# Sliding-window attention: heads processed in pairs on the two halves of the array rows, with matching changes to output grouping, normalisation and task admission

A Trainium2 kernel in Tile, reviewed for correctness before it was run.

## The reference

~~~python
import jax
import jax.numpy as jnp
from jax import lax
import numpy as np
D_MODEL = 2048
BATCH = 1
SEQ = 256
DEPTH = 2
MLSTM_HEADS = 4
MLSTM_V_DIM = D_MODEL // (2 * MLSTM_HEADS)
MLSTM_QK_DIM = MLSTM_V_DIM // 2
MLSTM_CHUNK = 64
CONV_WIDTH = 4
HEAD_DIM = 64
ATTN_HEADS = D_MODEL // (2 * HEAD_DIM)
KV_HEADS = 4
WINDOW = 128
ATTN_BLOCK = WINDOW
D_FF = 4 * D_MODEL
NORM_EPS = 1e-6
N_MOD = 6
MLSTM_QK_W = MLSTM_HEADS * MLSTM_QK_DIM
MLSTM_V_W = MLSTM_HEADS * MLSTM_V_DIM
ATTN_Q_W = ATTN_HEADS * HEAD_DIM
ATTN_KV_W = KV_HEADS * HEAD_DIM
D_MIX = MLSTM_V_W + ATTN_Q_W
IN_SIZES = (MLSTM_QK_W, MLSTM_QK_W, MLSTM_V_W, MLSTM_V_W, MLSTM_HEADS, MLSTM_HEADS, ATTN_Q_W, ATTN_KV_W, ATTN_KV_W)
D_IN = sum(IN_SIZES)
kernel_name = 'hymba_mlstm_swa_sink_alibi_sandwich_adaln'
def rms_norm(x, g):
    xf = x.astype(jnp.float32)
    y = xf * lax.rsqrt(jnp.mean(xf * xf, axis=-1, keepdims=True) + NORM_EPS)
    return (y * g.astype(jnp.float32)).astype(x.dtype)
def causal_depthwise_conv(x, w, b):
    y = lax.conv_general_dilated(
        x, w[:, None, :].astype(x.dtype), window_strides=(1,),
        padding=((CONV_WIDTH - 1, 0),), dimension_numbers=('NWC', 'WIO', 'NWC'),
        feature_group_count=x.shape[-1])
    return y + b.astype(x.dtype)
def mlstm_chunkwise(q, k, v, i_pre, f_pre):
    B, S, H, Dk = q.shape
    Dv = v.shape[-1]
    L = MLSTM_CHUNK
    NC = S // L
    q = q.reshape(B, NC, L, H, Dk) * (Dk ** -0.5)
    k = k.reshape(B, NC, L, H, Dk)
    v = v.reshape(B, NC, L, H, Dv)
    ig = i_pre.reshape(B, NC, L, H)
    b = jnp.cumsum(jax.nn.log_sigmoid(f_pre).reshape(B, NC, L, H), axis=2)
    b_end = b[:, :, -1]
    a = b_end[:, :, None] - b + ig
    m_loc = jnp.max(a, axis=2)
    kw = k * jnp.exp(a - m_loc[:, :, None])[..., None]
    C_loc = jnp.einsum('bclhk,bclhv->bchkv', kw, v)
    n_loc = jnp.sum(kw, axis=2)
    def step(carry, inp):
        C, n, m = carry
        be, ml, Cl, nl = inp
        m_new = jnp.maximum(be + m, ml)
        s_prev = jnp.exp(be + m - m_new)
        s_loc = jnp.exp(ml - m_new)
        C_new = s_prev[..., None, None] * C + s_loc[..., None, None] * Cl
        n_new = s_prev[..., None] * n + s_loc[..., None] * nl
        return (C_new, n_new, m_new), (C, n, m)
    init = (jnp.zeros((B, H, Dk, Dv), q.dtype), jnp.zeros((B, H, Dk), q.dtype), jnp.zeros((B, H), q.dtype))
    xs = tuple(jnp.moveaxis(t, 1, 0) for t in (b_end, m_loc, C_loc, n_loc))
    _, (C_prev, n_prev, m_prev) = lax.scan(step, init, xs)
    C_prev = jnp.moveaxis(C_prev, 0, 1)
    n_prev = jnp.moveaxis(n_prev, 0, 1)
    m_prev = jnp.moveaxis(m_prev, 0, 1)
    causal = jnp.tril(jnp.ones((L, L), dtype=bool))
    Dlog = b[:, :, :, None, :] - b[:, :, None, :, :] + ig[:, :, None, :, :]
    Dlog = jnp.where(causal[None, None, :, :, None], Dlog, -jnp.inf)
    inter = b + m_prev[:, :, None, :]
    m_t = jnp.maximum(inter, jnp.max(Dlog, axis=3))
    Pqk = jnp.exp(Dlog - m_t[:, :, :, None, :]) * jnp.einsum('bcthd,bcshd->bctsh', q, k)
    s_inter = jnp.exp(inter - m_t)
    num = (jnp.einsum('bctsh,bcshv->bcthv', Pqk, v)
           + s_inter[..., None] * jnp.einsum('bcthd,bchdv->bcthv', q, C_prev))
    den = jnp.sum(Pqk, axis=3) + s_inter * jnp.einsum('bcthd,bchd->bcth', q, n_prev)
    h = num / jnp.maximum(jnp.abs(den), jnp.exp(-m_t))[..., None]
    return h.reshape(B, S, H, Dv)
def sliding_window_sink_attention(q, k, v, sinks):
    B, S, Hq, Dh = q.shape
    Hkv = k.shape[2]
    G = Hq // Hkv
    T = ATTN_BLOCK
    NB = S // T
    f32 = jnp.float32
    qb = q.astype(f32).reshape(B, NB, T, Hkv, G, Dh) * (Dh ** -0.5)
    def banded(t):
        tb = t.astype(f32).reshape(B, NB, T, Hkv, Dh)
        prev = jnp.pad(tb, ((0, 0), (1, 0), (0, 0), (0, 0), (0, 0)))[:, :-1]
        return jnp.concatenate([prev, tb], axis=2)
    kb, vb = banded(k), banded(v)
    scores = jnp.einsum('bnqhgd,bnkhd->bnhgqk', qb, kb)
    r = jnp.arange(T)[:, None]
    u = jnp.arange(2 * T)[None, :]
    dist = r + T - u
    key_pos = jnp.arange(NB)[:, None] * T + jnp.arange(2 * T)[None, :] - T
    valid = ((dist >= 0) & (dist < WINDOW))[None] & (key_pos >= 0)[:, None, :]
    slopes = jnp.exp2(-8.0 * (jnp.arange(Hq, dtype=f32) + 1.0) / Hq).reshape(Hkv, G)
    alibi = -slopes[:, :, None, None] * dist.astype(f32)
    scores = jnp.where(valid[None, :, None, None], scores + alibi[None, None], -jnp.inf)
    sink = sinks.astype(f32).reshape(Hkv, G)[None, None, :, :, None, None]
    m = jnp.maximum(jnp.max(scores, axis=-1, keepdims=True), sink)
    p = jnp.exp(scores - m)
    probs = p / (jnp.sum(p, axis=-1, keepdims=True) + jnp.exp(sink - m))
    out = jnp.einsum('bnhgqk,bnkhd->bnqhgd', probs, vb)
    return out.reshape(B, S, Hq, Dh)
def token_mixer(h, w_in, conv_w, conv_b, b_i, b_f, g_mlstm_head, g_attn_out, attn_sinks, w_out):
    B, S, _ = h.shape
    f32 = jnp.float32
    proj = h @ w_in
    offs = [int(o) for o in np.cumsum(IN_SIZES)[:-1]]
    q_m, k_m, v_m, o_m, i_pre, f_pre, q_a, k_a, v_a = jnp.split(proj, offs, axis=-1)
    qk = jax.nn.silu(causal_depthwise_conv(jnp.concatenate([q_m, k_m], axis=-1), conv_w, conv_b))
    q_m, k_m = jnp.split(qk, 2, axis=-1)
    hm = mlstm_chunkwise(
        q_m.reshape(B, S, MLSTM_HEADS, MLSTM_QK_DIM).astype(f32),
        k_m.reshape(B, S, MLSTM_HEADS, MLSTM_QK_DIM).astype(f32),
        v_m.reshape(B, S, MLSTM_HEADS, MLSTM_V_DIM).astype(f32),
        (i_pre + b_i).astype(f32), (f_pre + b_f).astype(f32))
    hm = rms_norm(hm, g_mlstm_head) * jax.nn.sigmoid(o_m.reshape(B, S, MLSTM_HEADS, MLSTM_V_DIM).astype(f32))
    hm = hm.reshape(B, S, MLSTM_V_W).astype(h.dtype)
    ha = sliding_window_sink_attention(
        q_a.reshape(B, S, ATTN_HEADS, HEAD_DIM),
        k_a.reshape(B, S, KV_HEADS, HEAD_DIM),
        v_a.reshape(B, S, KV_HEADS, HEAD_DIM), attn_sinks)
    ha = rms_norm(ha.reshape(B, S, ATTN_Q_W), g_attn_out).astype(h.dtype)
    return jnp.concatenate([hm, ha], axis=-1) @ w_out
def squared_relu_mlp(h, w_up, w_down):
    return jnp.square(jax.nn.relu(h @ w_up)) @ w_down
def setup_inputs(seed: int = 0) -> dict:
    key = jax.random.key(seed)
    ks = jax.random.split(key, 24)
    nrm = jax.random.normal
    L = DEPTH
    def gain(k, shape):
        return 1.0 + 0.05 * nrm(k, shape, jnp.float32)
    return {
        'x': nrm(ks[0], (BATCH, SEQ, D_MODEL), jnp.float32),
        'c': nrm(ks[1], (BATCH, D_MODEL), jnp.float32),
        'w_ada': 0.5 * D_MODEL ** -0.5 * nrm(ks[2], (L, D_MODEL, N_MOD * D_MODEL), jnp.float32),
        'b_ada': 0.02 * nrm(ks[3], (L, N_MOD * D_MODEL), jnp.float32),
        'g_pre_mix': gain(ks[4], (L, D_MODEL)),
        'g_post_mix': gain(ks[5], (L, D_MODEL)),
        'g_pre_mlp': gain(ks[6], (L, D_MODEL)),
        'g_post_mlp': gain(ks[7], (L, D_MODEL)),
        'w_in': D_MODEL ** -0.5 * nrm(ks[8], (L, D_MODEL, D_IN), jnp.float32),
        'conv_w': CONV_WIDTH ** -0.5 * nrm(ks[9], (L, CONV_WIDTH, 2 * MLSTM_QK_W), jnp.float32),
        'conv_b': 0.02 * nrm(ks[10], (L, 2 * MLSTM_QK_W), jnp.float32),
        'b_i': 0.1 * nrm(ks[11], (L, MLSTM_HEADS), jnp.float32),
        'b_f': jnp.linspace(3.0, 6.0, MLSTM_HEADS, dtype=jnp.float32)[None, :] + 0.1 * nrm(ks[12], (L, MLSTM_HEADS), jnp.float32),
        'g_mlstm_head': gain(ks[13], (L, MLSTM_HEADS, MLSTM_V_DIM)),
        'g_attn_out': gain(ks[14], (L, ATTN_Q_W)),
        'attn_sinks': 0.5 * nrm(ks[15], (L, ATTN_HEADS), jnp.float32),
        'w_out': D_MIX ** -0.5 * nrm(ks[16], (L, D_MIX, D_MODEL), jnp.float32),
        'w_up': D_MODEL ** -0.5 * nrm(ks[17], (L, D_MODEL, D_FF), jnp.float32),
        'w_down': D_FF ** -0.5 * nrm(ks[18], (L, D_FF, D_MODEL), jnp.float32),
    }
def reference(x, c, w_ada, b_ada, g_pre_mix, g_post_mix, g_pre_mlp, g_post_mlp, w_in, conv_w, conv_b,
              b_i, b_f, g_mlstm_head, g_attn_out, attn_sinks, w_out, w_up, w_down):
    c_act = jax.nn.silu(c)
    for l in range(DEPTH):
        mod = c_act @ w_ada[l] + b_ada[l]
        shift_a, scale_a, gate_a, shift_m, scale_m, gate_m = [m[:, None, :] for m in jnp.split(mod, N_MOD, axis=-1)]
        h = rms_norm(x, g_pre_mix[l]) * (1.0 + scale_a) + shift_a
        y = token_mixer(h, w_in[l], conv_w[l], conv_b[l], b_i[l], b_f[l], g_mlstm_head[l],
                        g_attn_out[l], attn_sinks[l], w_out[l])
        x = x + gate_a * rms_norm(y, g_post_mix[l])
        h = rms_norm(x, g_pre_mlp[l]) * (1.0 + scale_m) + shift_m
        y = squared_relu_mlp(h, w_up[l], w_down[l])
        x = x + gate_m * rms_norm(y, g_post_mlp[l])
    return x
_drawn_inputs = setup_inputs
def setup_inputs(seed=0):
    import zlib
    import numpy as np
    out = dict(_drawn_inputs(seed))
    spreads = {}
    factors = {'g_post_mlp': 2.854,
     'conv_b': 8.0,
     'b_i': 64.0,
     'g_mlstm_head': 21.615,
     'g_attn_out': 11.638,
     'g_post_mix': 2.751,
     'attn_sinks': 3.57}
    for name, (base, spread) in spreads.items():
        noise = np.random.default_rng([zlib.crc32(name.encode()), seed]).standard_normal(out[name].shape)
        drawn = base * np.exp(spread * noise) if base else spread * noise
        out[name] = jnp.asarray(drawn.astype(out[name].dtype))
    for name, factor in factors.items():
        out[name] = (out[name] * factor).astype(out[name].dtype)
    return out
~~~

## The kernel before

This version passed the check below.

Parts that the change does not touch are left out, as marked.

~~~python
from contextlib import ExitStack, nullcontext
import concourse.bass as bass
import concourse.tile as tile
from concourse import mybir
from concourse._compat import with_exitstack
F32 = mybir.dt.float32
F32R = mybir.dt.float32r
BF16 = mybir.dt.bfloat16
I32 = mybir.dt.int32
AF = mybir.ActivationFunctionType
ALU = mybir.AluOpType
AX = mybir.AxisListType
PSUM = bass.MemoryType.PSUM
P = 128
D = 2048
KT = D // P
S = 256
DEPTH = 2
EPS = 1e-6
NH = 4
DK = 128
DV = 256
BIG = 1e30
NL = 234
O_GPM, O_GPL, O_CW, O_CB, O_GM, O_GA, O_SK, O_BI = 0, 16, 32, 64, 72, 80, 88, 104
O_BA, O_GQM, O_GQL = 106, 202, 218
NCOL = DEPTH * NL
K_ID, K_DIST, K_CAUS = 0, 128, 512
NCONST = 640
@with_exitstack
def hymba_kernel(ctx: ExitStack, tc: tile.TileContext, x_d, c_d, cols_d, cons_d, wada_d,
                 wst_d, wsu_d, win_d, wg_d, wout_d, wup_d, wdn_d, out_d):
    nc = tc.nc
    V, A, T, G = nc.vector, nc.scalar, nc.tensor, nc.gpsimd
    def pool(name, bufs=1, **kw):
        return ctx.enter_context(tc.tile_pool(name=name, bufs=bufs, **kw))
# ... lines 37 to 50 left out
    x = xp.tile([P, 2, D], F32, name="x")
    cols = cp.tile([P, NCOL], F32, name="cols")
    cons = cp.tile([P, NCONST], F32, name="cons")
    cact = cp.tile([P, D], F32, name="cact")
    zrow = cp.tile([4, P], F32, name="zrow")
    orow = cp.tile([4, P], F32, name="orow")
# ... lines 57 to 61 left out
    YW = 2 * (DV + 1)
    CH = [slice(c * 512, (c + 1) * 512) for c in range(4)]
    TK = [slice(0, P), slice(P, S)]
    def ytile(name):
        return yp.tile([P, YW], F32, tag="y", name=name)[:, 0:512]
    def square_sum(src, acc, name, **kw):
        jk = jkp.tile([P, 512], BF16, tag="jk", name=name)
# ... lines 69 to 73 left out
    def rsqrt(ssq, n_over, n, name):
        v, y, t = [smp.tile([P, n], F32, tag=f"rs_{a}", name=f"{name}_{a}") for a in "vyt"]
# ... lines 76 to 87 left out
    SHA, SCA, GTA, SHM, SCM, GTM = range(6)
    plan = []
    def halves(kind, l, u, src):
        return [("w", [((kind, l, u), 8 * i)], src[i]) for i in range(2)]
    def ada_items(l, vs, j0=0, j1=KT // 2):
        return [("a", l, v, jp) for jp in range(j0, j1) for v in vs]
    def weave(ws, *segments):
# ... lines 95 to 103 left out
    FIRST = (UV0, UKV, UQ0, UQ1)
    NUP = (4, 2)
    LAST = (0, 1, 2, 3)
# ... lines 107 to 147 left out
    LA, RING, AHEAD = 2, 4, 5
    raws, splits = {}, {}
    st = {"load": 0, "split": 0, "mm": 0}
    modc = [colp.tile([P, 6, KT], F32, name=f"modc{l}") for l in range(DEPTH)]
    modn = {}
    def load_to(n):
        while st["load"] <= min(n, len(loads) - 1):
            k = st["load"]
            raw = rawp.tile([P, 2048], F32, tag="raw", name=f"raw{k}")
# ... lines 157 to 161 left out
    def ada_op():
# ... lines 163 to 177 left out
        if gate:
            V.tensor_tensor(m, m, lcol(l, O_GQM if v == GTA else O_GQL, KT), ALU.mult)
    def ada_until(l, *vs, n=KT):
        while any(modn.get((l, v), 0) < n for v in vs):
            ada_op()
    def split():
# ... lines 184 to 189 left out
        hi = hip.tile([P, 2, 512], F32R, tag="whi", name=f"whi{s}")
        lo = lop.tile([P, 2, 512], F32R, tag="wlo", name=f"wlo{s}")
# ... lines 192 to 199 left out
    def prefill(n=LA):
        while st["split"] < min(st["mm"] + n, len(subs)):
            split()
    def take():
# ... lines 204 to 206 left out
    class Task:
        def __init__(self, gen):
            self.gen, self.done = gen, False
            tasks.append(self)
        def advance(self):
            try:
                next(self.gen)
            except StopIteration:
                self.done = True
                tasks.remove(self)
        def finish(self):
            n = 0
            while not self.done:
                n += 1
                assert n < 500
# ... lines 222 to 226 left out
    def side():
        for t in list(tasks):
            if not t.done:
                t.advance()
    def xalloc(name):
        live["x"] += 1
        assert live["x"] <= 4, name
        return ps_x.tile([P, 512], F32, tag="x", name=name)
    def xdone(n=1):
        live["x"] -= n
    class Unit:
        def __init__(self, name, unit, nk, act, body, spare=False):
            self.unit, self.nk, self.act, self.body, self.spare = unit, nk, act, body, spare
            self.started = [False, False]
            if spare:
                self.ps = [xalloc(f"{name}_{b}") for b in range(2)]
            else:
                self.ps = [ps_mm.tile([P, 512], F32, tag="mm", name=f"{name}_{b}") for b in range(2)]
# ... lines 245 to 264 left out
        def run(self):
            self.slabs(self.nk // 2)
            return self.ps
        def products(self, o, b, pairs, kt):
            last = kt == self.nk - 1
            for i, (a, w) in enumerate(pairs):
                T.matmul(o, a, w, start=not self.started[b], stop=last and i == 2, skip_group_check=True)
                self.started[b] = True
    def body_xs(u, xh, xl, wh, wl, kt, toks=(0, 1)):
        for tok in toks:
            h, l_ = xh[:, TK[tok]], xl[:, TK[tok]]
            u.products(u.ps[tok], tok, ((h, wh), (l_, wh), (h, wl)), kt)
    def body_ws(u, xh, xl, wh, wl, kt):
        for j in range(4):
            cs = slice(j * P, (j + 1) * P)
            u.products(u.ps[j // 2][:, (j % 2) * S:(j % 2) * S + S], j // 2,
                       ((wh[:, cs], xh), (wh[:, cs], xl), (wl[:, cs], xh)), kt)
    def body_mix(u, xh, xl, wh, wl, kt):
        for j in range(2):
            cs = slice(j * P, (j + 1) * P)
            u.products(u.ps[0][:, j * S:j * S + S], 0, ((wh[:, cs], xh), (wh[:, cs], xl), (wl[:, cs], xh)), kt)
        for tok in range(2):
            h, l_ = xh[:, TK[tok]], xl[:, TK[tok]]
            u.products(u.ps[1][:, tok * S:tok * S + S], 1,
                       ((h, wh[:, 256:512]), (l_, wh[:, 256:512]), (h, wl[:, 256:512])), kt)
# ... lines 290 to 292 left out
    def gate_rows(l, v):
        while modn.get((l, v), 0) < KT or live["x"] > 3:
            yield
        ps = xalloc(f"psg{l}_{v}")
        T.transpose(ps[0:KT, 0:P], modc[l][:, v, :], ident)
        row = smp.tile([P, 4, P], F32, tag="hf", bufs=2, name=f"grow{l}_{v}")[0:KT, 0, :]
        V.tensor_copy(row, ps[0:KT, 0:P])
        xdone()
        dr = drp.tile([KT, P], F32, tag="gdr", name=f"gdr{l}_{v}")
        nc.sync.dma_start(dr, row)
        gp = gpp.tile([P, D], F32, tag="gp", name=f"gp{l}_{v}")
        nc.sync.dma_start(gp, dr.rearrange("a b -> (a b)").partition_broadcast(P))
        gps[l, v] = gp
    class PreNorm:
        def __init__(self, tag, l, vsc, vsh, yg=None, ssy=None):
            self.tag, self.l, self.vsc, self.vsh, self.yg, self.ssy = tag, l, vsc, vsh, yg, ssy
            self.xn, self.groups = {}, {}
        def update(self, tok, store=False):
            if self.yg is None:
                return
            tot = smp.tile([P, 1], F32, tag="ssq1", name=f"sst{self.tag}_{tok}")
            V.tensor_reduce(tot, self.ssy[:, tok, :], AX.X, ALU.add)
            r = rsqrt(tot, D, 1, f"rp{self.tag}_{tok}")
            for c in range(4):
                xc = x[:, tok, CH[c]]
                V.scalar_tensor_tensor(xc, self.yg[c][tok], r, xc, ALU.mult, ALU.add)
                if store:
                    nc.sync.dma_start(out_d[tok, :, CH[c]], xc)
        def norm(self, tok):
            self.update(tok)
            tag = self.tag
            sq = smp.tile([P, 4], F32, tag="ssq4", name=f"sq{tag}_{tok}")
            for c in range(4):
                last_sq = square_sum(x[:, tok, CH[c]], sq[:, c:c + 1], f"jk{tag}_{tok}_{c}")
            ssq = smp.tile([P, 1], F32, tag="ssq1", name=f"ssq{tag}_{tok}")
            V.tensor_reduce(ssq, sq, AX.X, ALU.add)
            r = rsqrt(ssq, D, 1, f"rn{tag}_{tok}")
            for c in range(4):
                o = self.xn[c, tok] = ytile(f"xn{tag}_{c}_{tok}")
                if c % 2:
                    A.activation(o, x[:, tok, CH[c]], AF.Copy, scale=r)
                else:
                    last_xn = V.tensor_scalar(o, x[:, tok, CH[c]], r, None, ALU.mult).ins
            return last_sq, last_xn
        def group(self, g, tok):
            tag, l = self.tag, self.l
            ada_until(l, self.vsc, self.vsh, n=4 * g + 4)
            if g not in self.groups:
                self.groups[g] = [htp.tile([P, 4, S], F32R, tag=f"ht{a}", name=f"ht{a}{tag}_{g}") for a in "hl"]
            hh, hl = [t[:, :, TK[tok]] for t in self.groups[g]]
            ps = xalloc(f"pst{tag}_{g}_{tok}")
            for k in range(4):
                T.transpose(ps[:, k * P:(k + 1) * P], self.xn[g, tok][:, k * P:(k + 1) * P], ident)
            hf = smp.tile([P, 4, P], F32, tag="hf", bufs=2, name=f"hf{tag}_{g}_{tok}")
            for k in range(4):
                kt = 4 * g + k
                gc, sc = [modc[l][:, v, kt:kt + 1] for v in (self.vsc, self.vsh)]
                pk = ps[:, k * P:(k + 1) * P]
                A.activation(hf[:, k, :], pk, AF.Identity, bias=sc, scale=gc)
            xdone()
            A.activation(hh, hf, AF.Copy)
            V.tensor_tensor(hl, hf, hh.bitcast(F32), ALU.subtract)
        def turn_in(self, xnT, tok, g0=0):
            for g in range(g0, 4):
                ps = xalloc(f"pst{self.tag}_{g}_{tok}")
                for k in range(4):
                    T.transpose(ps[:, k * P:(k + 1) * P], self.xn[g, tok][:, k * P:(k + 1) * P], ident)
                o = xnT[g][:, :, TK[tok]]
                p4 = ps.rearrange("p (k t) -> p k t", k=4)
                if g % 2:
                    A.activation(o, p4, AF.Copy)
                else:
                    V.tensor_copy(o, p4)
                xdone()
        def modulate(self, e, xnT, hfp):
            tag, l, g = self.tag, self.l, e // 2
            ada_until(l, self.vsc, self.vsh, n=2 * e + 2)
            if g not in self.groups:
                self.groups[g] = [htp.tile([P, 4, S], F32R, tag=f"ht{a}", name=f"ht{a}{tag}_{g}") for a in "hl"]
            hh, hl = [t[:, 2 * (e % 2):2 * (e % 2) + 2, :] for t in self.groups[g]]
            hf = hfp.tile([P, 2, S], F32, tag="r", name=f"hfs{tag}_{e}")
            for k in range(2):
# ... lines 375 to 377 left out
                if k % 2:
                    A.activation(hf[:, k, :], src, AF.Identity, bias=sc, scale=gc)
                else:
                    V.tensor_scalar(hf[:, k, :], src, gc, sc, ALU.mult, ALU.add)
            A.activation(hh, hf, AF.Copy)
            V.tensor_tensor(hl, hf, hh.bitcast(F32), ALU.subtract)
        def __call__(self, kt):
            hh, hl = self.groups[kt // 4]
            return hh[:, kt % 4, :], hl[:, kt % 4, :]
    def turn(last_mm, evac, nrm, make, staged=None):
        def mid():
# ... lines 389 to 397 left out
        units = [make[0]()]
        units[0].slabs_by_token(lambda: None)
        hold.update(hi=None, lo=None)
        if staged:
            order, wide, small, done = staged
            xnT = {g: wide.tile([P, 4, S], F32, tag="sl", name=f"xnT{nrm.tag}_{g}") for g in (2, 3)}
            for tok in range(2):
                nrm.turn_in(xnT, tok, 2)
            for m in make[1:]:
                units.append(m())
                units[-1].slabs(4)
            for e in range(4, 8):
                nrm.modulate(e, xnT, small)
                for u in order:
                    units[u].slabs(1)
                    if e == 7 and u < 3:
                        done(u, units[u])
            return units
        for m in make[1:]:
            units.append(m())
            units[-1].slabs(4)
        for g in (2, 3):
# ... lines 420 to 422 left out
    crow = gpp.tile([P, D], F32, tag="gp", name="crow")[0:1, :]
# ... lines 424 to 428 left out
    for c in range(4):
        ps = xalloc(f"psc{c}")
        T.matmul(ps, orow[0:1, :], crow[:, CH[c]], start=True, stop=True)
        sg = ytile(f"sgc{c}")
        A.activation(sg, ps, AF.Sigmoid)
        V.tensor_tensor(cact[:, CH[c]], ps, sg, ALU.mult)
        xdone()
    hT = PreNorm("a0", 0, SCA, SHA)
    starts = []
    for l in range(DEPTH):
        L = str(l)
        def unit(u, body, nm, spare=False):
            return Unit(f"{nm}{L}", ("in", l, u), KT, hT, body, spare)
        if l == 0:
            with tc.tile_pool(name="start", bufs=1) as stp, tc.tile_pool(name="start2", bufs=2) as stp2:
                xnT = [stp.tile([P, 4, S], F32, name=f"xnT{g}") for g in range(4)]
                for tok in range(2):
                    hT.norm(tok)
                    hT.turn_in(xnT, tok)
                first = [unit(UV0, body_xs, "vm0"), unit(UKV, body_mix, "kva"),
                         unit(UQ0, body_ws, "qa0", True), unit(UQ1, body_ws, "qa1", True)]
                for e in range(8):
                    hT.modulate(e, xnT, stp2)
                    for u in first:
                        u.slabs(1)
        gate_a = Task(gate_rows(l, GTA))
        mix = ExitStack()
        qkp = mix.enter_context(tc.tile_pool(name="qk" + L, bufs=3))
        vp = mix.enter_context(tc.tile_pool(name="v" + L, bufs=1))
        tp = mix.enter_context(tc.tile_pool(name="tmp" + L, bufs=2))
        fl = {}
        def walloc(name, count=1):
            live["w"] += count
            assert live["w"] <= 7, name
            return tp.tile([P, 384], F32, tag="w", bufs=7, name=name)
        def talloc(name):
            live["t"] += 1
            assert live["t"] <= 3, name
            return tp.tile([P, 2, S], F32, tag="t2k", bufs=3, name=name)
        ha = {}
        kaT = vp.tile([P, 2, S], F32, name=f"kaT{L}")
        vat = vp.tile([P, 2, S], F32, name=f"vat{L}")
        ssa = smp.tile([P, 2, 4], F32, tag="ssa", name=f"ssa{L}")
        mx, nm, sm, es = [vp.tile([P, 16, 2], F32, name=f"{n}{L}") for n in ("mx", "nm", "sm", "es")]
        sk = lcol(l, O_SK, 16)
        def evac_kv(ps):
            A.activation(kaT, pair(ps[0]), AF.Copy)
            A.activation(vat, pair(ps[1]), AF.Copy)
            fl["kv"] = True
            yield
        def evac_qa(un, u):
            live["q"] += 1
            qa = qkp.tile([P, 4, S], F32, tag="qk", name=f"qa{L}_{u}")
            for b in range(2):
                A.activation(qa[:, 2 * b:2 * b + 2, :], pair(un.ps[b]), AF.Copy, scale=0.125)
            if un.spare:
                xdone(2)
            fl["qa", u] = qa
            yield
        def swa_head(h, po):
            u, hh = h // 8, h % 8
            base, j = 64 * (hh // 4), hh % 4
            qt = fl["qa", u][base:base + 64, j, :]
            kt_ = kaT[base:base + 64, u, :]
            live["w"] += 1
            pss = xalloc(f"pss{L}_{h}")
            T.matmul(pss[:, 0:P], qt[:, TK[0]], kt_[:, TK[0]], start=True, stop=True)
            T.matmul(pss[:, P:3 * P], qt[:, TK[1]], kt_, start=True, stop=True)
            yield
            s = walloc(f"s{L}_{h}", 0)
            V.scalar_tensor_tensor(s, dist, -(2.0 ** (-8.0 * (h + 1) / 16.0)), pss[:, 0:384],
                                   ALU.mult, ALU.add)
            xdone()
            V.tensor_reduce(mx[:, h, 0:1], s[:, 0:P], AX.X, ALU.max)
            V.tensor_reduce(mx[:, h, 1:2], s[:, P:384], AX.X, ALU.max)
            V.tensor_scalar(nm[:, h, :], mx[:, h, :], sk[:, h:h + 1], -1.0, ALU.max, ALU.mult)
            yield
            A.activation(s[:, 0:P], s[:, 0:P], AF.Exp, bias=nm[:, h, 0:1], accum_out=sm[:, h, 0:1])
            A.activation(s[:, P:384], s[:, P:384], AF.Exp, bias=nm[:, h, 1:2], accum_out=sm[:, h, 1:2])
            yield
            while live["x"] > 3:
                yield
            pt = xalloc(f"pt{L}_{h}")
            for b in range(3):
                T.transpose(pt[:, b * P:(b + 1) * P], s[:, b * P:(b + 1) * P], ident)
            yield
            sT = walloc(f"sT{L}_{h}", 0)
            A.activation(sT, pt[:, 0:384], AF.Copy)
            xdone()
            yield
            vs = slice((h // 4) * 64, (h // 4) * 64 + 64)
            c0 = (h % 4) * 64
            o0, o1 = po[:, c0:c0 + 64], po[:, 256 + c0:256 + c0 + 64]
            T.matmul(o0, sT[:, 0:P], vat[:, 0, vs], start=True, stop=True)
            T.matmul(o1, sT[:, P:2 * P], vat[:, 0, vs], start=True, stop=False)
            T.matmul(o1, sT[:, 2 * P:3 * P], vat[:, 1, vs], start=False, stop=True)
            live["w"] -= 1
        def swa_out(g, po):
            hs = slice(4 * g, 4 * g + 4)
            for b in range(2):
                V.tensor_tensor(es[:, hs, b], nm[:, hs, b], sk[:, hs], ALU.add)
            A.activation(es[:, hs, :], es[:, hs, :], AF.Exp)
            V.tensor_tensor(sm[:, hs, :], sm[:, hs, :], es[:, hs, :], ALU.add)
            V.reciprocal(sm[:, hs, :], sm[:, hs, :])
            yield
            o0 = (g % 2) * 256
            for b in range(2):
                if g % 2 == 0:
                    ha[g // 2, b] = ytile(f"ha{L}_{g // 2}_{b}")
                o = ha[g // 2, b][:, o0:o0 + 256]
                V.tensor_tensor(o.rearrange("p (h d) -> p h d", h=4),
                                po[:, b * 256:b * 256 + 256].rearrange("p (h d) -> p h d", h=4),
                                sm[:, hs, b:b + 1].broadcast_to([P, 4, 64]), ALU.mult)
            xdone()
            yield
            for b in range(2):
                square_sum(ha[g // 2, b][:, o0:o0 + 256], ssa[:, b, g:g + 1], f"jka{L}_{g}_{b}")
            yield
        def swa():
            while ("qa", 0) not in fl or "kv" not in fl:
                yield
            fly, nxt, outs, po = [], 0, [], None
            while nxt < 16 or fly or outs:
                for f in list(fly):
                    try:
                        next(f[0])
                    except StopIteration:
                        fly.remove(f)
                        live["q"] -= f[1] % 8 == 7
                        if f[1] % 4 == 3:
                            outs.append(swa_out(f[1] // 4, f[2]))
                            po = None
                for o in list(outs):
                    try:
                        next(o)
                    except StopIteration:
                        outs.remove(o)
                ok = nxt < 16 and len(fly) < 4 and ("qa", nxt // 8) in fl
                if ok and nxt % 4 == 0:
                    ok = po is None and live["x"] <= 1
                    if ok:
                        po = xalloc(f"po{L}_{nxt // 4}")
                if ok and live["x"] <= 3 and live["w"] <= 6 and po is not None:
                    f = (swa_head(nxt, po), nxt, po)
                    next(f[0])
                    fly.append(f)
                    nxt += 1
                yield
            sst = smp.tile([P, 2], F32, tag="ssq2", name=f"ssat{L}")
            V.tensor_reduce(sst, ssa, AX.X, ALU.add)
            ra = rsqrt(sst, 1024, 2, f"ra{L}")
            yield
            for u in range(2):
                for b in range(2):
                    V.tensor_scalar(ha[u, b], ha[u, b], ra[:, b:b + 1], None, ALU.mult)
                yield
            fl["swa"] = True
        def conv_silu(ps, u, out_scale):
            while live["q"] > 2:
                yield
            live["q"] += 1
            z = qkp.tile([P, 4, S], F32, tag="qk", name=f"z{L}_{u}")
            for j in range(4):
                ft = u * 4 + j
                pj = ps[j // 2][:, (j % 2) * S:(j % 2) * S + S]
                w = lcol(l, O_CW + ft * 4, 4)
                A.activation(z[:, j, :], pj, AF.Identity, bias=lcol(l, O_CB + ft, 1), scale=w[:, 3:4])
                for d in range(1, 4):
                    V.scalar_tensor_tensor(z[:, j, d:], pj[:, :S - d], w[:, 3 - d:4 - d], z[:, j, d:],
                                           ALU.mult, ALU.add)
                yield
            while live["t"] > 1:
                yield
            sg = [talloc(f"e{L}_{u}_{hlf}") for hlf in range(2)]
            for hlf in range(2):
                A.activation(sg[hlf], z[:, 2 * hlf:2 * hlf + 2, :], AF.Sigmoid)
            yield
            for hlf in range(2):
                zz = z[:, 2 * hlf:2 * hlf + 2, :]
                V.scalar_tensor_tensor(zz, zz, out_scale, sg[hlf], ALU.mult, ALU.mult)
            live["t"] -= 2
            fl["z", u] = z
        wg = tp.tile([P, KT, 8], F32, tag="wg", bufs=1, name=f"wg{L}")
        wgh = tp.tile([P, KT, 8], F32R, tag="wgh", bufs=1, name=f"wgh{L}")
        wgl = tp.tile([P, KT, 8], F32R, tag="wgl", bufs=1, name=f"wgl{L}")
        gc = vp.tile([P, 20], F32, name=f"gc{L}")
        mp = vp.tile([4, 1], F32, name=f"mp{L}")
        def gates():
            nc.sync.dma_start(wg, wg_d[l])
            A.activation(wgh, wg, AF.Copy)
            V.tensor_tensor(wgl, wg, wgh.bitcast(F32), ALU.subtract)
            while "gates" not in fl or live["x"] > 3:
                yield
            psg = xalloc(f"psgate{L}")
            for kt in range(KT):
                xh, xl = hT(kt)
                for i, (w, a) in enumerate(((wgh, xh), (wgh, xl), (wgl, xh))):
                    T.matmul(psg[0:8, 0:S], w[:, kt, :], a, start=kt == 0 and i == 0,
                             stop=kt == KT - 1 and i == 2)
            yield
            while live["t"] > 2:
                yield
            r1 = smp.tile([P, 2, S], F32, tag="hf", bufs=2, name=f"rows1{L}")
            r2 = smp.tile([P, 2, S], F32, tag="hf", bufs=2, name=f"rows2{L}")
# ... lines 633 to 635 left out
            t1, fg = r3[0:4, 0, :], r3[0:4, 1, :]
            V.tensor_scalar(both, psg[0:8, 0:S], lcol(l, O_BI, 1)[0:8], None, ALU.add)
            xdone()
            yield
            while live["x"] > 3:
                yield
            psf = xalloc(f"psf{L}")
            T.matmul(psf[0:4, 0:S], ident[0:8, 4:8], both, start=True, stop=True)
            V.tensor_copy(fg, psf[0:4, 0:S])
            xdone()
            V.scalar_tensor_tensor(t1, fg, -1.0, fg, ALU.mult, ALU.min)
            yield
            A.activation(t1, t1, AF.Exp)
            yield
            V.tensor_scalar(t2, t1, 1.0, None, ALU.add)
            yield
            A.activation(lf, t2, AF.Ln)
            V.scalar_tensor_tensor(t1, t2, -1.0, t1, ALU.add, ALU.subtract)
            V.reciprocal(t2, t2)
            V.tensor_tensor(t1, t1, t2, ALU.mult)
            yield
            V.tensor_tensor(lf, lf, t1, ALU.subtract)
            V.scalar_tensor_tensor(lf, fg, 0.0, lf, ALU.min, ALU.subtract)
            for c in range(2):
                V.tensor_tensor_scan(bc[:, TK[c]], orow, lf[:, TK[c]], 0.0, ALU.mult, ALU.add)
            yield
            u_, m_, emm, g_, ub = both[0:4], lf, fg, t2, t1
            V.tensor_tensor(u_, u_, bc, ALU.subtract)
            V.tensor_scalar(ub[:, TK[0]], u_[:, TK[0]], bc[:, P - 1:P], None, ALU.add)
            V.tensor_tensor_scan(g_[:, TK[0]], zrow, u_[:, TK[0]], 0.0, ALU.add, ALU.max)
            V.tensor_tensor(mp, bc[:, P - 1:P], g_[:, P - 1:P], ALU.add)
            V.tensor_tensor_scan(g_[:, TK[1]], zrow, u_[:, TK[1]], mp, ALU.add, ALU.max)
            V.tensor_tensor(m_, bc, g_, ALU.add)
            yield
            A.activation(emm, m_, AF.Exp, scale=-1.0)
            yield
            while live["x"] > 3:
                yield
            psc = xalloc(f"pscol{L}")
            for i, (r_, c) in enumerate(((u_, 0), (u_, 1), (ub, 0), (emm, 0), (emm, 1))):
                T.transpose(psc[:, 4 * i:4 * i + 4], r_[:, TK[c]], ident[0:4, 0:4])
            V.tensor_copy(gc, psc[:, 0:20])
            xdone()
            live["t"] -= 1
            fl["g"] = g_
        va = {}
        frs = vp.tile([P, NH, 2], F32, name=f"frs{L}")
        def head(tok, h):
            return va[tok, h // 2][:, h % 2, 0:DV]
        def evac_v(ps, u):
            for tok in range(2):
                v_ = yp.tile([P, YW], F32, tag="y", name=f"va{L}_{tok}_{u}").rearrange("p (h d) -> p h d", h=2)
                G.memset(v_[:, :, DV:DV + 1], 1.0)
                A.activation(v_[:, :, 0:DV], pair(ps[tok]), AF.Copy)
                va[tok, u] = v_
            yield
        def mlstm_weights(h):
            pg = xalloc(f"pg{L}_{h}")
            T.matmul(pg[:, 0:S], ident[0:4, h:h + 1].broadcast_to([4, P]), fl["g"], start=True, stop=True)
            tm = walloc(f"tm{L}_{h}")
            for c in range(2):
                V.tensor_tensor(tm[:, TK[c]], pg[:, TK[c]], caus, ALU.add)
            V.tensor_copy(tm[:, S:S + P], pg[:, TK[1]])
            xdone()
            yield
            e = walloc(f"E{L}_{h}")
            for c in range(2):
                A.activation(e[:, 256 * c:256 * c + P], tm[:, TK[c]], AF.Exp, scale=-1.0,
                             bias=gc[:, 4 * c + h:4 * c + h + 1])
            A.activation(e[:, P:2 * P], tm[:, S:S + P], AF.Exp, scale=-1.0, bias=gc[:, 8 + h:9 + h])
            live["w"] -= 1
            yield
            while live["x"] > 3:
                yield
            pq = xalloc(f"pq{L}_{h}")
            q, k = fl["z", 0], fl["z", 1]
            T.matmul(pq[:, 0:S], k[:, h, TK[0]], q[:, h, :], start=True, stop=True)
            T.matmul(pq[:, S:S + P], k[:, h, TK[1]], q[:, h, TK[1]], start=True, stop=True)
            V.tensor_tensor(e, e, pq[:, 0:384], ALU.mult)
            xdone()
            fl["E", h] = e
            yield
        def mlstm_w():
            while "g" not in fl or ("z", 1) not in fl:
                yield
            for h in range(NH):
                while live["x"] > 3 or live["w"] > 5:
                    yield
                yield from mlstm_weights(h)
            live["q"] -= 2
        def mlstm_out():
            while ("E", NH - 1) not in fl or (1, 1) not in va or "swa" not in fl:
                yield
            for h in range(NH):
                while live["x"] > 2:
                    yield
                ssm = smp.tile([P, 2], F32, tag="ssm", name=f"ssm{L}_{h}")
                rd = smp.tile([P, 2], F32, tag="rd", name=f"rd{L}_{h}")
                e = fl["E", h]
                pn = [xalloc(f"pn{L}_{h}_{c}") for c in range(2)]
                v0, v1 = [va[c, h // 2][:, h % 2, :] for c in range(2)]
                T.matmul(pn[0][:, 0:DV + 1], e[:, 0:P], v0, start=True, stop=True)
                T.matmul(pn[1][:, 0:DV + 1], e[:, P:2 * P], v0, start=True, stop=False)
                T.matmul(pn[1][:, 0:DV + 1], e[:, 2 * P:3 * P], v1, start=False, stop=True)
                live["w"] -= 1
                dn = smp.tile([P, 2], F32, tag="dn", name=f"dn{L}_{h}")
                for c in range(2):
                    V.tensor_copy(dn[:, c:c + 1], pn[c][:, DV:DV + 1])
                V.scalar_tensor_tensor(dn, dn, -1.0, dn, ALU.mult, ALU.max)
                for c in range(2):
                    V.tensor_tensor(dn[:, c:c + 1], dn[:, c:c + 1], gc[:, 12 + 4 * c + h:13 + 4 * c + h], ALU.max)
                V.reciprocal(rd, dn)
                yield
                for c in range(2):
                    square_sum(pn[c][:, 0:DV], ssm[:, c:c + 1], f"jkm{L}_{h}_{c}", scale=rd[:, c:c + 1])
                    A.activation(head(c, h), pn[c][:, 0:DV], AF.Copy)
                xdone(2)
                rr = rsqrt(ssm, DV, 2, f"rm{L}_{h}")
                V.tensor_tensor(frs[:, h, :], rr, rd, ALU.mult)
                fl["hm", h] = True
                yield
        def ogate(ps, u):
            while live["t"] > 1:
                yield
            sg = [talloc(f"og{L}_{u}_{tok}") for tok in range(2)]
            for tok in range(2):
                A.activation(sg[tok], pair(ps[tok]), AF.Sigmoid)
            yield
            while ("hm", 2 * u + 1) not in fl:
                yield
            for tok in range(2):
# ... lines 767 to 769 left out
            live["t"] -= 2
            fl["og", u] = True
        cg = {}
        def concat(i):
            while ("swa" if i < 2 else ("og", i - 2)) not in fl:
                yield
            gains = lcol(l, O_GA + 4 * i, 4) if i < 2 else lcol(l, O_GM + 4 * (i - 2), 4)
            def src(tok, k):
                if i < 2:
                    return ha[i, tok][:, k * P:(k + 1) * P]
                return va[tok, i - 2][:, k // 2, (k % 2) * P:(k % 2 + 1) * P]
            hh, hl = [htp.tile([P, 4, S], F32R, tag=f"ht{a}", name=f"ct{a}{L}_{i}") for a in "hl"]
            for q in range(2):
                while live["x"] > 3:
                    yield
                ps = xalloc(f"psct{L}_{i}_{q}")
                for kk in range(2):
                    for tok in range(2):
                        T.transpose(ps[:, kk * S + tok * P:kk * S + (tok + 1) * P], src(tok, 2 * q + kk), ident)
                for kk in range(2):
                    k = 2 * q + kk
                    pk = ps[:, kk * S:(kk + 1) * S]
                    A.activation(hh[:, k, :], pk, AF.Copy, scale=gains[:, k:k + 1])
                    V.scalar_tensor_tensor(hl[:, k, :], pk, gains[:, k:k + 1], hh[:, k, :].bitcast(F32),
                                           ALU.mult, ALU.subtract)
                xdone()
                yield
            cg[i] = (hh, hl)
        if l:
            first = starts
# ... lines 800 to 810 left out
        if l:
            for u in range(2):
                un = unit((UQ0, UQ1)[u], body_ws, f"qa{u}")
                un.run()
                Task(evac_qa(un, u))
        Task(conv_silu(unit(UQM, body_ws, "qm").run(), 0, DK ** -0.5))
        Task(conv_silu(unit(UKM, body_ws, "km").run(), 1, 1.0))
        fl["gates"] = True
        Task(mlstm_w())
        Task(evac_v(unit(UV1, body_xs, "vm1").run(), 1))
# ... lines 821 to 825 left out
        uo1.slabs(2)
        tcs.append(Task(concat(1)))
        uo1.slabs(3)
        tcs.append(Task(concat(2)))
        Task(ogate(uo1.ps, 1))
        tcs.append(Task(concat(3)))
        cT = lambda kt: (cg[kt // 4][0][:, kt % 4, :], cg[kt // 4][1][:, kt % 4, :])
        yg = [[None, None] for _ in range(4)]
        ssy = smp.tile([P, 2, 4], F32, tag="ssy", name=f"ssy{L}")
        def evac_out(ps, c, tok):
            yg[c][tok] = ytile(f"yg{L}_{c}_{tok}")
            square_sum(ps[tok], ssy[:, tok, c:c + 1], f"jko{L}_{c}_{tok}")
            V.tensor_tensor(yg[c][tok], ps[tok], gps[l, GTA][:, CH[c]], ALU.mult)
        def evac_out_task(ps, c):
# ... lines 840 to 843 left out
        for c in range(4):
# ... lines 845 to 860 left out
            if c < 3:
                tes.append(Task(evac_out_task(un.ps, c)))
        for t in tes:
            t.finish()
        hT2 = PreNorm("m" + L, l, SCM, SHM, yg, ssy)
        mlp = ExitStack()
        sp = mlp.enter_context(tc.tile_pool(name="s" + L, bufs=3))
        rp = mlp.enter_context(tc.tile_pool(name="r" + L, bufs=2))
        sT_ = {}
        ysum = [[None, None] for _ in range(4)]
        ssm_ = smp.tile([P, 2, 4], F32, tag="ssy", name=f"ssm_{L}")
        def s_tiles(u):
            sT_[u] = [sp.tile([P, 4, S], F32R, tag=f"s{a}", name=f"s{a}{L}_{u}") for a in "hl"]
            return sT_[u]
        def evac_up(un, u):
            ps = un.ps
            sh, sl = s_tiles(u)
            for b in range(2):
                r = rp.tile([P, 2, S], F32, tag="r", name=f"r{L}_{u}_{b}")
# ... lines 880 to 887 left out
        def evac_up_tokens(un, u):
            ps = un.ps
            sh, sl = s_tiles(u)
            for tok in range(2):
                r = rp.tile([P, 2, S], F32, tag="r", name=f"r{L}_{u}_{tok}")
# ... lines 893 to 931 left out
        def down(e, c):
            def hs(kt):
                sh, sl = sT_[2 * e + kt // 4]
                return sh[:, kt % 4, :], sl[:, kt % 4, :]
# ... lines 936 to 970 left out
def kernel(**inputs):
# ... lines 972 to 1036 left out
    for name, v in feeds.items():
        v = _np.ascontiguousarray(v)
        arrays[f"in_{name}_dram"] = v
        args.append(nc.dram_tensor(f"in_{name}_dram", v.shape, _mybir.dt.from_np(v.dtype), kind="ExternalInput").ap())
    args.append(nc.dram_tensor("out_0_dram", (2, P, D), _mybir.dt.float32, kind="ExternalOutput").ap())
# ... lines 1042 to 1046 left out
~~~

## The change

Heads `h` and `h + 4` keep their queries and keys on partitions 0-63 and 64-127, so their score matmuls use different row groups of the PE array. `swa_pair` issues them alternately into two PSUM tiles so that they can overlap, then runs softmax, transposes and value products for both heads. An output group becomes two such pairs, so `swa_out` addresses `sm`, `nm`, `es`, the sinks and `ha` through rearranged views. The task loop now admits pairs, with limits adjusted for two score tiles and two work tiles per admission.

~~~diff
--- before.py
+++ after.py
@@ -484,93 +484,105 @@
             if un.spare:
                 xdone(2)
             fl["qa", u] = qa
             yield
-        def swa_head(h, po):
-            u, hh = h // 8, h % 8
-            base, j = 64 * (hh // 4), hh % 4
-            qt = fl["qa", u][base:base + 64, j, :]
-            kt_ = kaT[base:base + 64, u, :]
-            live["w"] += 1
-            pss = xalloc(f"pss{L}_{h}")
-            T.matmul(pss[:, 0:P], qt[:, TK[0]], kt_[:, TK[0]], start=True, stop=True)
-            T.matmul(pss[:, P:3 * P], qt[:, TK[1]], kt_, start=True, stop=True)
-            yield
-            s = walloc(f"s{L}_{h}", 0)
-            V.scalar_tensor_tensor(s, dist, -(2.0 ** (-8.0 * (h + 1) / 16.0)), pss[:, 0:384],
-                                   ALU.mult, ALU.add)
+        def by_group(t, u, i):
+            return t.rearrange("p (u a i b) c -> p u i a b c", u=2, a=2, i=2, b=2)[:, u, i]
+        def swa_pair(h, po):
+            u, j, heads = h // 8, h % 4, (h, h + 4)
+            live["w"] += 2
+            pss = [xalloc(f"pss{L}_{g}") for g in heads]
+            for c0, c1, tok, keys in ((0, P, 0, TK[0]), (P, 3 * P, 1, slice(0, S))):
+                for a in range(2):
+                    rows = slice(64 * a, 64 * a + 64)
+                    T.matmul(pss[a][:, c0:c1], fl["qa", u][rows, j, TK[tok]], kaT[rows, u, keys],
+                             start=True, stop=True)
+            yield
+            s = [walloc(f"s{L}_{g}", 0) for g in heads]
+            for a, g in enumerate(heads):
+                V.scalar_tensor_tensor(s[a], dist, -(2.0 ** (-8.0 * (g + 1) / 16.0)), pss[a][:, 0:384],
+                                       ALU.mult, ALU.add)
+                xdone()
+                V.tensor_reduce(mx[:, g, 0:1], s[a][:, 0:P], AX.X, ALU.max)
+                V.tensor_reduce(mx[:, g, 1:2], s[a][:, P:384], AX.X, ALU.max)
+                V.tensor_scalar(nm[:, g, :], mx[:, g, :], sk[:, g:g + 1], -1.0, ALU.max, ALU.mult)
+            yield
+            for a, g in enumerate(heads):
+                A.activation(s[a][:, 0:P], s[a][:, 0:P], AF.Exp, bias=nm[:, g, 0:1], accum_out=sm[:, g, 0:1])
+                A.activation(s[a][:, P:384], s[a][:, P:384], AF.Exp, bias=nm[:, g, 1:2],
+                             accum_out=sm[:, g, 1:2])
+            yield
+            for a, g in enumerate(heads):
+                while live["x"] > 3:
+                    yield
+                pt = xalloc(f"pt{L}_{g}")
+                for b in range(3):
+                    T.transpose(pt[:, b * P:(b + 1) * P], s[a][:, b * P:(b + 1) * P], ident)
+                yield
+                sT = walloc(f"sT{L}_{g}", 0)
+                A.activation(sT, pt[:, 0:384], AF.Copy)
+                xdone()
+                yield
+                vs = slice((g // 4) * 64, (g // 4) * 64 + 64)
+                c0 = (2 * a + h % 2) * 64
+                o0, o1 = po[:, c0:c0 + 64], po[:, 256 + c0:256 + c0 + 64]
+                T.matmul(o0, sT[:, 0:P], vat[:, 0, vs], start=True, stop=True)
+                T.matmul(o1, sT[:, P:2 * P], vat[:, 0, vs], start=True, stop=False)
+                T.matmul(o1, sT[:, 2 * P:3 * P], vat[:, 1, vs], start=False, stop=True)
+                live["w"] -= 1
+        def swa_out(g, po):
+            u, i = g // 2, g % 2
+            nmg, smg, esg = [by_group(t, u, i) for t in (nm, sm, es)]
+            skg = sk.rearrange("p (u a i b) -> p u i a b", u=2, a=2, i=2, b=2)[:, u, i]
+            for b in range(2):
+                V.tensor_tensor(esg[:, :, :, b], nmg[:, :, :, b], skg, ALU.add)
+            A.activation(esg, esg, AF.Exp)
+            V.tensor_tensor(smg, smg, esg, ALU.add)
+            V.reciprocal(smg, smg)
+            yield
+            out = []
+            for b in range(2):
+                if i == 0:
+                    ha[u, b] = ytile(f"ha{L}_{u}_{b}")
+                o = ha[u, b].rearrange("p (a i d) -> p i a d", a=2, i=2)[:, i]
+                out.append(o)
+                V.tensor_tensor(o.rearrange("p a (h d) -> p a h d", h=2),
+                                po[:, b * 256:b * 256 + 256].rearrange("p (a h d) -> p a h d", a=2, h=2),
+                                smg[:, :, :, b].unsqueeze(3).broadcast_to([P, 2, 2, 64]), ALU.mult)
             xdone()
-            V.tensor_reduce(mx[:, h, 0:1], s[:, 0:P], AX.X, ALU.max)
-            V.tensor_reduce(mx[:, h, 1:2], s[:, P:384], AX.X, ALU.max)
-            V.tensor_scalar(nm[:, h, :], mx[:, h, :], sk[:, h:h + 1], -1.0, ALU.max, ALU.mult)
-            yield
-            A.activation(s[:, 0:P], s[:, 0:P], AF.Exp, bias=nm[:, h, 0:1], accum_out=sm[:, h, 0:1])
-            A.activation(s[:, P:384], s[:, P:384], AF.Exp, bias=nm[:, h, 1:2], accum_out=sm[:, h, 1:2])
-            yield
-            while live["x"] > 3:
-                yield
-            pt = xalloc(f"pt{L}_{h}")
-            for b in range(3):
-                T.transpose(pt[:, b * P:(b + 1) * P], s[:, b * P:(b + 1) * P], ident)
-            yield
-            sT = walloc(f"sT{L}_{h}", 0)
-            A.activation(sT, pt[:, 0:384], AF.Copy)
-            xdone()
-            yield
-            vs = slice((h // 4) * 64, (h // 4) * 64 + 64)
-            c0 = (h % 4) * 64
-            o0, o1 = po[:, c0:c0 + 64], po[:, 256 + c0:256 + c0 + 64]
-            T.matmul(o0, sT[:, 0:P], vat[:, 0, vs], start=True, stop=True)
-            T.matmul(o1, sT[:, P:2 * P], vat[:, 0, vs], start=True, stop=False)
-            T.matmul(o1, sT[:, 2 * P:3 * P], vat[:, 1, vs], start=False, stop=True)
-            live["w"] -= 1
-        def swa_out(g, po):
-            hs = slice(4 * g, 4 * g + 4)
+            yield
             for b in range(2):
-                V.tensor_tensor(es[:, hs, b], nm[:, hs, b], sk[:, hs], ALU.add)
-            A.activation(es[:, hs, :], es[:, hs, :], AF.Exp)
-            V.tensor_tensor(sm[:, hs, :], sm[:, hs, :], es[:, hs, :], ALU.add)
-            V.reciprocal(sm[:, hs, :], sm[:, hs, :])
-            yield
-            o0 = (g % 2) * 256
-            for b in range(2):
-                if g % 2 == 0:
-                    ha[g // 2, b] = ytile(f"ha{L}_{g // 2}_{b}")
-                o = ha[g // 2, b][:, o0:o0 + 256]
-                V.tensor_tensor(o.rearrange("p (h d) -> p h d", h=4),
-                                po[:, b * 256:b * 256 + 256].rearrange("p (h d) -> p h d", h=4),
-                                sm[:, hs, b:b + 1].broadcast_to([P, 4, 64]), ALU.mult)
-            xdone()
-            yield
-            for b in range(2):
-                square_sum(ha[g // 2, b][:, o0:o0 + 256], ssa[:, b, g:g + 1], f"jka{L}_{g}_{b}")
+                jk = jkp.tile([P, 512], BF16, tag="jk", name=f"jka{L}_{g}_{b}")
+                A.activation(jk[:, 0:256].rearrange("p (a d) -> p a d", a=2), out[b], AF.Square,
+                             accum_out=ssa[:, b, g:g + 1])
             yield
         def swa():
             while ("qa", 0) not in fl or "kv" not in fl:
                 yield
+            pairs = [8 * u + 2 * i + b for u in range(2) for i in range(2) for b in range(2)]
             fly, nxt, outs, po = [], 0, [], None
-            while nxt < 16 or fly or outs:
+            while nxt < 8 or fly or outs:
                 for f in list(fly):
                     try:
                         next(f[0])
                     except StopIteration:
                         fly.remove(f)
-                        live["q"] -= f[1] % 8 == 7
-                        if f[1] % 4 == 3:
-                            outs.append(swa_out(f[1] // 4, f[2]))
+                        live["q"] -= f[1] % 4 == 3
+                        if f[1] % 2:
+                            outs.append(swa_out(f[1] // 2, f[2]))
                             po = None
                 for o in list(outs):
                     try:
                         next(o)
                     except StopIteration:
                         outs.remove(o)
-                ok = nxt < 16 and len(fly) < 4 and ("qa", nxt // 8) in fl
-                if ok and nxt % 4 == 0:
+                ok = nxt < 8 and len(fly) < 3 and ("qa", nxt // 4) in fl
+                if ok and nxt % 2 == 0:
                     ok = po is None and live["x"] <= 1
                     if ok:
-                        po = xalloc(f"po{L}_{nxt // 4}")
-                if ok and live["x"] <= 3 and live["w"] <= 6 and po is not None:
-                    f = (swa_head(nxt, po), nxt, po)
+                        po = xalloc(f"po{L}_{nxt // 2}")
+                if ok and live["x"] <= 2 and live["w"] <= 5 and po is not None:
+                    f = (swa_pair(pairs[nxt], po), nxt, po)
                     next(f[0])
                     fly.append(f)
                     nxt += 1
                 yield
~~~

## The check

The check is the build for the chip, then a run in the instruction-level simulator with its race detector on. The run must end, and the outputs must be finite and agree with the reference within bounds. The ways it can end:

A. it passes
B. a data race: two accesses to the same memory (SBUF, PSUM or DRAM) that nothing orders, a PSUM bank conflict among them
C. a semaphore race: a wait that different increments can meet, or an increment or clear that is not ordered with a wait and can change what the wait sees
D. deadlock or hang: instructions wait on each other for ever, whether the build finds the cycle, the simulator stops, or the run times out
E. NaN or inf turns up in an output or on the way
F. wrong values: finite, but they differ from the reference by more than the check allows
G. a read of memory that was never written or still holds another tile's data, or an access out of bounds
H. the build refuses the kernel: no space, an operand or instruction that the hardware rules do not allow, or a check of the builder such as low-precision accumulation
I. the chip stops the program with an error

## The review, before the run

**Head mapping.** `pairs` is 0,1,2,3,8,9,10,11, so pair index `nxt` has u = nxt//4 and group nxt//2 = 2u+i. Head 8u+4a+j reads `qa` rows 64a and `kaT[rows, u]`, which is KV head 2u+a. `vs` uses g//4 = 2u+a as well. The slope uses `g + 1`, and the sink, `mx`, `nm` and `sm` use column `g`. All agree with the old code.

**Output layout.** `po` column (2a+b)*64 matches the `(a h d)` view. The `ha` column is 256a+128i+64b+d, which equals 64*(4a+2i+b)+d, so `concat` sees the old order. The `by_group` strides on a [16,2] tile are a=8, b=2, c=1, which selects the group's four heads. `skg` strides are 4 and 1. Each group squares only columns it has written, so the half of `ha` still unwritten at i=0 is not read. The four `ssa` columns still cover 1024 values.

**Operand shapes.** The widest operands have three free dimensions: [P,2,2,64] for the scaling and [P,2,2,2] for Exp and reciprocal. This should fit the three-dimensional tensor_tensor pattern. `unsqueeze(3)` on a three-dimensional view gives [P,2,2,1] for the broadcast. `accum_out` over a [P,2,128] input must sum both free dimensions. The Trainium skill's activation-table page describes the accumulator as adding along the free dimension, and one instruction has one accumulator. This is a small builder or simulator risk.

**PSUM banks.** The interleaved score matmuls write `pss[0]` from rows 0-63 and `pss[1]` from rows 64-127. These are separate one-bank tiles. The Trainium skill's PSUM page forbids different row tiles in the same bank at once, and that does not occur here. In `po`, the start/accumulate pair for `o1` is issued without a yield in between. Same-tile accesses keep their order, so another head's `start=True` cannot split it.

**x slots (4).**
- A group opens at `live["x"] <= 1`. `po` makes 2 and two `pss` make 4.
- The next step releases both `pss` unconditionally.
- The odd pair needs x<=2. Each `pt` waits while x>3. `xdone` counts match the allocations.
- `po` is cleared only when the odd pair ends. The even pair steps first and is not overtaken, so `fly` is empty at each group start.

**po allocated but pair not admitted.** This would stall for ever, because `po is None` would then fail on every trip. Admission needs x<=2, which holds after the allocation, and w<=5. With `fly` empty, w comes only from `mlstm_w`: at most three E tiles plus `tm` plus `e` = 5. It cannot stall.

**w slots (7).** A pair counts 2. `sT` takes over from its own `s`, whose transposes are already issued, so the count matches live tiles. The count falls by one per head.

**Least trusted place.** `mlstm_weights` yields between `tm` and `e`. With two E tiles, one pair in flight and `tm`, w is 5. Admitting the odd pair would give 7, and `e` would then trip `assert live["w"] <= 7`.

For this, A of head 2 must fall between the even and odd launches. When the even pair launches with the old `po` still held, x is 4 and `mlstm_w` waits on `live["x"] > 3`. On the next trip the odd pair is normally launched first.

The old code had the same exposure (admission at w<=6 with a step of 1). The group period is unchanged: the last of four staggered heads ended at t+8, and now the odd pair ends at t+8. `live["q"]` drops at the same moment, so `conv_silu` and `mlstm_w` start at about the same time as before. By then most of the attention should be past its launches. The task-stepping code is not fully visible, so some risk remains.

**Sync and numerics.** Tile orders every cross-engine access and no manual semaphores exist. The arithmetic per head is unchanged. `es`, `sm` and `nm` are written for the group before they are read.

A 0.87, B 0.02, C 0.01, D 0.02, E 0.01, F 0.02, G 0.01, H 0.04, I 0.00

Forecast: A.

## The result

The version passed the check. It also gave the right result on a Trainium2 chip.

## Why

**Head and column mapping.** The four index rules below, which place a head's data, agree with one another.
- `pairs` yields 0,1,2,3,8,9,10,11. `swa_pair` adds the partner `h + 4`, so all 16 heads appear once.
- Head 8u+4a+2i+b writes `po` at `c0 = (2 * a + h % 2) * 64`, and `swa_out` reads it back as `"p (a h d) -> p a h d"`.
- `by_group` picks the same four heads out of `sm`, `nm` and `es`, and `skg` does so for the sinks.
- The store view `"p (a i d) -> p i a d"` places a head at 64·(4a+2i+b). That is the old 64·(h % 8), so `concat` needs no change.

Keeping the old contiguous `hs` slice here would have paired two of each group's four heads with another head's denominator. Group 0 would also have read columns 2 and 3 of `nm` and `sm` before any head wrote them (not run).

**Score tiles.** The two heads of a pair are issued alternately, from rows 0-63 and rows 64-127. They write `pss[0]` and `pss[1]`, which are separate tiles of one bank each. Had one bank held scores of both heads, different row tiles would have written it (not run).

**Accumulation in `po`.** Both pairs of a group share `po`. The three value matmuls of a head stand together, with no `yield` between `start=True, stop=False` and `start=False, stop=True`. The other pair therefore cannot be traced between them and clear the partial sum.

**The x count.** A group opens at `live["x"] <= 1`. Then `po` makes 2 and two score tiles make 4, which is the limit in `xalloc`. With the old admission limit of 3, two score tiles could have made 5 and tripped the assertion (not run).

**The po that is taken but not used.** `po` is allocated before the test `live["w"] <= 5`. If that test failed on an even pair, `po` would stay set and `po is None` would fail on every later trip.
- At that point `fly` is empty, so in the code shown only `mlstm_weights` holds w.
- It drops `tm` before the yield that follows `e`. Between trips it holds at most three E tiles plus one, or four finished E tiles. That is 4, under the limit.

The odd pair may be refused for a while, for example with four E tiles plus the even pair. The even pair needs nothing from the odd one, gives its count back, and the odd pair can then enter once x is at most 2.

**Completion order.** `po = None` and the call of `swa_out` hang on the odd pair alone (`if f[1] % 2`). This is sound only if the even pair ends first. `fly` is stepped in launch order, so on each trip the even pair is stepped before the odd pair.

**An open interleaving.** With two E tiles, the even pair and `tm`, w is 5. Admitting the odd pair then makes 7, and `e` would trip `assert live["w"] <= 7`. No line shown forbids this outright. Three E tiles, `tm` and an even pair with one head finished make the same 5. The build passed, so neither tripped the assertion in this version. The old code allowed a like case, with admission at 6 and a step of 1.

**What is not settled.** The task-stepping code is only partly printed, so the trips on which `mlstm_w` meets the pairs cannot be counted out. No timing is given, so nothing shows whether the row halves overlap.

## On a chip

Matmuls on different row halves may run at the same time; the Trainium skill's PSUM page says that two row tiles then writing one bank and quadrant raise a collision or give silently wrong sums. Here the code gives each half its own tile, and the chip run gave the right result. Whether the matmuls really overlapped rests on nothing shown.

## The review in hindsight

The forecast was right. The deciding steps were the column arithmetic ("64*(4a+2i+b)+d, so `concat` sees the old order") and the count of x, which reaches 4 and no more.

Two steps are looser than they could be. The review bounds w at a group start by "at most three E tiles plus `tm` plus `e` = 5". `live["w"] -= 1` stands before the yield after `e`, so the figure between trips is 4; the conclusion stands with more room.

The stall argument also treats only the even pair. The odd pair can be refused at w = 6, and it still enters later because the even pair finishes without it.

The doubt about `assert live["w"] <= 7` was a real gap in the admission rule, correctly weighed as carried over from the old code. The doubt about `accum_out` over a two-dimensional free pattern was settled by the check and the chip run.

## What to carry to other kernels

When work is regrouped, write the old and the new column of one element as formulas in the same indices, and compare them for every tensor that crosses the change. When one admission takes two slots instead of one, recompute every limit, and check that nothing taken before a refused test is kept for ever. Matmuls meant to overlap on different row groups should write different PSUM banks.
